# Moving the feed-forward operand differences of the seven-product scheme from the vector engine to the gpsimd engine, with the output-block release waits extended to match

A Trainium2 kernel in raw Bass, reviewed for correctness before it was run.

## The reference

~~~python
import math
import jax, jax.numpy as jnp
from jax import lax
import numpy as np
D_MODEL = 1024
BATCH = 1
SEQ = 1024
DEPTH = 2
CHUNK = 64
N_META = 16
N_A_LAYERS = DEPTH // 2
N_B_LAYERS = DEPTH - N_A_LAYERS
GDN_HEADS = 8
GDN_HEAD_DIM = 128
GDN_WIDTH = GDN_HEADS * GDN_HEAD_DIM
CONV_WIDTH = 4
SB_HEADS = 16
SB_HEAD_DIM = 64
SB_WIDTH = SB_HEADS * SB_HEAD_DIM
SB_BLOCK = 128
D_FF = -(-(8 * D_MODEL) // (3 * 256)) * 256
GDN_IN_COLS = 4 * GDN_WIDTH + 2 * GDN_HEADS
EPS = 1e-6
kernel_name = "yoco_gdn_stickbreaking_hybrid"
def rms_norm(x, g):
    xf = x.astype(jnp.float32)
    y = xf * lax.rsqrt(jnp.mean(xf * xf, axis=-1, keepdims=True) + EPS)
    return (y * g.astype(jnp.float32)).astype(x.dtype)
def l2_normalize(x):
    return x * lax.rsqrt(jnp.sum(x * x, axis=-1, keepdims=True) + EPS)
def causal_depthwise_conv(x, w):
    L = x.shape[1]
    xp = jnp.pad(x, ((0, 0), (CONV_WIDTH - 1, 0), (0, 0)))
    return sum(xp[:, i:i + L] * w[i] for i in range(CONV_WIDTH))
def gated_delta_chunked(q, k, v, g, beta):
    b, nh, L, dk = q.shape
    dv = v.shape[-1]
    n = L // CHUNK
    q = q.reshape(b, nh, n, CHUNK, dk) * (dk ** -0.5)
    k = k.reshape(b, nh, n, CHUNK, dk)
    v = v.reshape(b, nh, n, CHUNK, dv)
    g = g.reshape(b, nh, n, CHUNK)
    beta = beta.reshape(b, nh, n, CHUNK)
    G = jnp.cumsum(g, axis=-1)
    incl = jnp.tril(jnp.ones((CHUNK, CHUNK), dtype=bool))
    strict = jnp.tril(jnp.ones((CHUNK, CHUNK), dtype=bool), -1)
    diff = G[..., :, None] - G[..., None, :]
    decay = jnp.where(incl, jnp.exp(jnp.where(incl, diff, 0.0)), 0.0)
    kk = jnp.einsum('bhnid,bhnjd->bhnij', k, k)
    lower = jnp.eye(CHUNK, dtype=q.dtype) + jnp.where(strict, beta[..., :, None] * decay * kk, 0.0)
    rhs = jnp.concatenate([beta[..., None] * v, (beta * jnp.exp(G))[..., None] * k], axis=-1)
    sol = lax.linalg.triangular_solve(lower, rhs, left_side=True, lower=True, unit_diagonal=True)
    u_base = sol[..., :dv]
    w_corr = sol[..., dv:]
    attn = jnp.einsum('bhnid,bhnjd->bhnij', q, k) * decay
    q_dec = q * jnp.exp(G)[..., None]
    g_last = G[..., -1]
    k_dec = k * jnp.exp(g_last[..., None] - G)[..., None]
    def step(S, inp):
        u_b, w_c, a_c, qd, kd, gl = inp
        u = u_b - jnp.einsum('bhcd,bhde->bhce', w_c, S)
        o = jnp.einsum('bhcd,bhde->bhce', qd, S) + jnp.einsum('bhij,bhje->bhie', a_c, u)
        S = S * jnp.exp(gl)[..., None, None] + jnp.einsum('bhcd,bhce->bhde', kd, u)
        return S, o
    xs = tuple(jnp.moveaxis(t, 2, 0) for t in (u_base, w_corr, attn, q_dec, k_dec, g_last))
    S0 = jnp.zeros((b, nh, dk, dv), dtype=q.dtype)
    _, o = lax.scan(step, S0, xs)
    return jnp.moveaxis(o, 0, 2).reshape(b, nh, L, dv)
def gdn_mixer(h, w_in, conv_w, a_log, dt_bias, onorm_g, w_out):
    b, L, _ = h.shape
    proj = h @ w_in
    qkv = jax.nn.silu(causal_depthwise_conv(proj[..., :3 * GDN_WIDTH], conv_w)).astype(jnp.float32)
    gate = proj[..., 3 * GDN_WIDTH:4 * GDN_WIDTH].astype(jnp.float32)
    a_in = proj[..., 4 * GDN_WIDTH:4 * GDN_WIDTH + GDN_HEADS].astype(jnp.float32)
    b_in = proj[..., 4 * GDN_WIDTH + GDN_HEADS:].astype(jnp.float32)
    heads = lambda t: t.reshape(b, L, GDN_HEADS, GDN_HEAD_DIM).transpose(0, 2, 1, 3)
    q = l2_normalize(heads(qkv[..., :GDN_WIDTH]))
    k = l2_normalize(heads(qkv[..., GDN_WIDTH:2 * GDN_WIDTH]))
    v = heads(qkv[..., 2 * GDN_WIDTH:])
    g = (-jnp.exp(a_log.astype(jnp.float32)) * jax.nn.softplus(a_in + dt_bias.astype(jnp.float32))).transpose(0, 2, 1)
    beta = jax.nn.sigmoid(b_in).transpose(0, 2, 1)
    front = (-N_META) % CHUNK
    back = (-(front + L)) % CHUNK
    p4 = ((0, 0), (0, 0), (front, back), (0, 0))
    p3 = ((0, 0), (0, 0), (front, back))
    o = gated_delta_chunked(jnp.pad(q, p4), jnp.pad(k, p4), jnp.pad(v, p4), jnp.pad(g, p3), jnp.pad(beta, p3))
    o = o[:, :, front:front + L].transpose(0, 2, 1, 3)
    o = o * lax.rsqrt(jnp.mean(o * o, axis=-1, keepdims=True) + EPS) * onorm_g.astype(jnp.float32)
    o = o * jax.nn.silu(gate.reshape(b, L, GDN_HEADS, GDN_HEAD_DIM))
    return o.reshape(b, L, GDN_WIDTH).astype(h.dtype) @ w_out
def shared_kv(h, norm_g, w_kv):
    b, L, _ = h.shape
    kv = (rms_norm(h, norm_g) @ w_kv).astype(jnp.float32).reshape(b, L, 2, SB_HEADS, SB_HEAD_DIM)
    return kv[:, :, 0].transpose(0, 2, 1, 3), kv[:, :, 1].transpose(0, 2, 1, 3)
def sb_mixer(h, k_sh, v_sh, w_q, w_o):
    b, L, _ = h.shape
    q = (h @ w_q).astype(jnp.float32).reshape(b, L, SB_HEADS, SB_HEAD_DIM).transpose(0, 2, 1, 3)
    pad = (-L) % SB_BLOCK
    Lp = L + pad
    p4 = ((0, 0), (0, 0), (0, pad), (0, 0))
    q, k, v = jnp.pad(q, p4), jnp.pad(k_sh, p4), jnp.pad(v_sh, p4)
    nb = Lp // SB_BLOCK
    q_blocks = q.reshape(b, SB_HEADS, nb, SB_BLOCK, SB_HEAD_DIM).transpose(2, 0, 1, 3, 4)
    key_pos = jnp.arange(Lp)
    scale = SB_HEAD_DIM ** -0.5
    def one_block(args):
        q_blk, blk = args
        q_pos = blk * SB_BLOCK + jnp.arange(SB_BLOCK)
        visible = key_pos[None, :] < q_pos[:, None]
        z = jnp.einsum('bhqd,bhkd->bhqk', q_blk, k) * scale
        log_beta = jax.nn.log_sigmoid(z)
        log_keep = jnp.where(visible, log_beta - z, 0.0)
        log_w = log_beta + lax.cumsum(log_keep, axis=3, reverse=True) - log_keep
        w = jnp.where(visible, jnp.exp(log_w), 0.0)
        return jnp.einsum('bhqk,bhkd->bhqd', w, v)
    o = lax.map(one_block, (q_blocks, jnp.arange(nb)))
    o = o.transpose(1, 2, 0, 3, 4).reshape(b, SB_HEADS, Lp, SB_HEAD_DIM)[:, :, :L]
    o = o.transpose(0, 2, 1, 3).reshape(b, L, SB_WIDTH).astype(h.dtype)
    return o @ w_o
def swiglu(h, w_gate_up, w_down):
    gu = h @ w_gate_up
    return (jax.nn.silu(gu[..., :D_FF]) * gu[..., D_FF:]) @ w_down
def setup_inputs(seed: int = 0) -> dict:
    key = jax.random.key(seed)
    ks = jax.random.split(key, 20)
    f32 = jnp.float32
    dense = lambda k, shape, fan_in: jax.random.normal(k, shape, f32) * (fan_in ** -0.5)
    gain = lambda k, shape: 1.0 + 0.02 * jax.random.normal(k, shape, f32)
    dt = jnp.exp(jax.random.uniform(ks[5], (N_A_LAYERS, GDN_HEADS), f32, math.log(1e-3), math.log(1e-1)))
    return {
        "x": jax.random.normal(ks[0], (BATCH, SEQ, D_MODEL), f32),
        "meta_tokens": jax.random.normal(ks[1], (N_META, D_MODEL), f32),
        "gdn_norm_g": gain(ks[2], (N_A_LAYERS, D_MODEL)),
        "gdn_w_in": dense(ks[3], (N_A_LAYERS, D_MODEL, GDN_IN_COLS), D_MODEL),
        "gdn_conv_w": dense(ks[4], (N_A_LAYERS, CONV_WIDTH, 3 * GDN_WIDTH), CONV_WIDTH),
        "gdn_a_log": jnp.log(jax.random.uniform(ks[6], (N_A_LAYERS, GDN_HEADS), f32, 1.0, 16.0)),
        "gdn_dt_bias": dt + jnp.log(-jnp.expm1(-dt)),
        "gdn_onorm_g": gain(ks[7], (N_A_LAYERS, GDN_HEAD_DIM)),
        "gdn_w_out": dense(ks[8], (N_A_LAYERS, GDN_WIDTH, D_MODEL), GDN_WIDTH),
        "kv_norm_g": gain(ks[9], (D_MODEL,)),
        "w_kv": dense(ks[10], (D_MODEL, 2 * SB_WIDTH), D_MODEL),
        "sb_norm_g": gain(ks[11], (N_B_LAYERS, D_MODEL)),
        "sb_w_q": dense(ks[12], (N_B_LAYERS, D_MODEL, SB_WIDTH), D_MODEL),
        "sb_w_o": dense(ks[13], (N_B_LAYERS, SB_WIDTH, D_MODEL), SB_WIDTH),
        "ffn_norm_g": gain(ks[14], (DEPTH, D_MODEL)),
        "ffn_w_gate_up": dense(ks[15], (DEPTH, D_MODEL, 2 * D_FF), D_MODEL),
        "ffn_w_down": dense(ks[16], (DEPTH, D_FF, D_MODEL), D_FF),
        "final_norm_g": gain(ks[17], (D_MODEL,)),
    }
def reference(x, meta_tokens, gdn_norm_g, gdn_w_in, gdn_conv_w, gdn_a_log, gdn_dt_bias,
              gdn_onorm_g, gdn_w_out, kv_norm_g, w_kv, sb_norm_g, sb_w_q, sb_w_o,
              ffn_norm_g, ffn_w_gate_up, ffn_w_down, final_norm_g):
    b = x.shape[0]
    meta = jnp.broadcast_to(meta_tokens.astype(x.dtype)[None], (b, N_META, D_MODEL))
    h = jnp.concatenate([meta, x], axis=1)
    k_sh = None
    v_sh = None
    for layer in range(DEPTH):
        if layer < N_A_LAYERS:
            h = h + gdn_mixer(rms_norm(h, gdn_norm_g[layer]), gdn_w_in[layer], gdn_conv_w[layer],
                              gdn_a_log[layer], gdn_dt_bias[layer], gdn_onorm_g[layer], gdn_w_out[layer])
        else:
            j = layer - N_A_LAYERS
            h = h + sb_mixer(rms_norm(h, sb_norm_g[j]), k_sh, v_sh, sb_w_q[j], sb_w_o[j])
        h = h + swiglu(rms_norm(h, ffn_norm_g[layer]), ffn_w_gate_up[layer], ffn_w_down[layer])
        if layer == N_A_LAYERS - 1:
            k_sh, v_sh = shared_kv(h, kv_norm_g, w_kv)
    return rms_norm(h, final_norm_g)[:, N_META:]
_drawn_inputs = setup_inputs
def setup_inputs(seed=0):
    import zlib
    import numpy as np
    out = dict(_drawn_inputs(seed))
    spreads = {}
    factors = {'gdn_onorm_g': 4.438,
     'kv_norm_g': 5.395,
     'sb_norm_g': 8.0,
     'ffn_norm_g': 3.021,
     'final_norm_g': 2.872}
    for name, (base, spread) in spreads.items():
        noise = np.random.default_rng([zlib.crc32(name.encode()), seed]).standard_normal(out[name].shape)
        drawn = base * np.exp(spread * noise) if base else spread * noise
        out[name] = __import__('jax').numpy.asarray(drawn.astype(out[name].dtype))
    for name, factor in factors.items():
        out[name] = (out[name] * factor).astype(out[name].dtype)
    return out
~~~

## The kernel before

This version passed the check below.

Parts that the change does not touch are left out, as marked.

~~~python
import concourse.bass as bass
from concourse import mybir
from contextlib import ExitStack
F32 = mybir.dt.float32
F32R = mybir.dt.float32r
BF16 = mybir.dt.bfloat16
ALU = mybir.AluOpType
ACT = mybir.ActivationFunctionType
D = 1024
KT = D // 128
SEQ = 1024
META = 16
L = SEQ + META
GH, GD = 8, 128
FF = 2816
EPS = 1e-6
C = 104
NC = L // C
HG = 4
GW = HG * C
LEVELS = 7
BELOW = [(2, 4, 26, 2), (4, 8, 13, 4), (8, 16, 6, 8), (16, 32, 3, 16), (32, 40, 2, 32)]
WIDTH = [52, 52, 48, 48, 64]
TXW = 2 * C + 256
NEG = -1e30
LOG_EXP = "natural_log_exp_and_others"
QB = SEQ // 128
PAIRS = 8
ALL_CH = [(0, 348), (348, 346), (694, 346)]
SEQ_CH = [(META, 512), (META + 512, 512)]
SEQ_NCH = [(META + 256 * i, 256) for i in range(4)]
FG = FF // 256
# ... lines 33 to 42 left out
P_IN = Phase(32, 4, ALL_CH, None)
P_GO = Phase(8, 4, ALL_CH, P_IN)
P_KV = Phase(16, 4, ALL_CH, P_GO)
P_Q = Phase(8, 4, SEQ_CH, P_KV)
P_O = Phase(8, 4, SEQ_CH, P_Q)
TAKEN0 = {P_IN: 6, P_GO: 102, P_KV: 126, P_Q: 174, P_O: 190}
SMALL = 15
OUT_BANK = [0, 2, 0, 2, 4, 6, 0, 2]
# ... lines 51 to 54 left out
CONSTS = 3 + sum(3 if w > 1 << v else 1 for v in range(LEVELS) for _, _, w in level_blocks(1 << v))
UNITS = [(h, i) for big in (7, 6, 5, 4) for h in range(2) for i in (big, 7 - big)]
NU = len(UNITS)
TURNS = [[(0, 1)], [(0, 2)], [(0, 3)], [(0, 3), (3, 1)], [(0, 4), (4, 1)], [(0, 4), (4, 2)], [(0, 4), (4, 3)],
         [(0, 3), (3, 3), (6, 2)]]
V_PARTS = [(0, 4), (4, 4), (8, 1)]
V_SLOT = {9: 0, 10: 1, 11: 2}
# ... lines 62 to 75 left out
TURN_NO = turn_numbers()
# ... lines 77 to 82 left out
X_OF = [0, 4, 1, 2, 5, 3, 6]
GP = 2 * FG
DOWN_K = [(0, 4), (4, 4), (8, 3)]
NP = GP + 4 * len(DOWN_K)
RING = (4, 5)
STEPS = [(p, i) for i in (0, 2, 6, 1, 3, 4, 5) for p in range(2)] + [(p, i) for p in range(2, GP) for i in range(7)]
# ... lines 89 to 91 left out
STEP_NO = {s: n for n, s in enumerate(STEPS)}
LAST_STEP = [max(STEP_NO[p, i] for i in range(7)) for p in range(NP)]
BLOCKS = [(0, 0), (1, 0), (1, 1), (0, 1)]
KEPT = {0: 0, 1: 1, 6: 2, 3: 3, 2: 4, 4: 5, 5: 6}
# ... lines 96 to 101 left out
ADDS = [(p, i, w, r) for p, i in STEPS for w, r in adds(p, i)]
READ_FROM = [max([e + 1 for e in range(a) if ADDS[e][0] == v[0] and ADDS[e][2] == v[3]], default=0) for a, v in enumerate(ADDS)]
FIRST_ADD = {s: min([a for a, v in enumerate(ADDS) if v[:2] == s], default=None) for s in STEPS}
READ_OUT = [max([a + 1 for a, v in enumerate(ADDS) if STEP_NO[v[:2]] <= n], default=0) for n in range(len(STEPS))]
COMPLETE = {(p, b): max(a + 1 for a, v in enumerate(ADDS) if v[0] == p and v[2] == b) for p in range(NP) for b in BLOCKS}
COMPLETE_STEP = {(p, b): max(STEP_NO[v[:2]] for v in ADDS if v[0] == p and v[2] == b) for p in range(NP) for b in BLOCKS}
GATE_STEP = {k: 8 if k == (0, (0, 0)) else COMPLETE_STEP[k] for k in COMPLETE_STEP if k[0] < GP and k[0] % 2 == 0}
FINISH_AT = {}
# ... lines 110 to 116 left out
SUM_AT = {}
# ... lines 118 to 123 left out
SUM_NO = {s: n for n, s in enumerate([(0, 5), (0, 3), (1, 5), (1, 3), (0, 1), (1, 1), (0, 6), (1, 6)]
                                     + [s for n in sorted(SUM_AT) for s in SUM_AT[n]])}
INTO_NO = {s: n for n, s in enumerate([s for n in sorted(FINISH_AT) for s in FINISH_AT[n] if s[0] >= GP])}
TILE_ORDER = [0, 1, 2, 3, 4, 5, 7, 6]
# ... lines 128 to 139 left out
Y_AT = {len(STEPS) - 5: [0, 1], len(STEPS) - 3: [2, 3], len(STEPS) - 2: [4, 5]}
REFILL_AT = {STEP_NO[GP + 4 * c, 0] + (-2, -1, 1, 2, 4, 5, 7)[i]: (c, i) for c in range(len(DOWN_K)) for i in range(7)}
def trunk(nc, x, meta_tokens, gdn_norm_g, gdn_w_in, gdn_conv_w, gdn_a_log, gdn_dt_bias, gdn_onorm_g,
# ... lines 143 to 145 left out
    s_in = nc.dram_tensor("s_in", (NC, 128, 32 * C), F32).ap()
    s_kh = nc.dram_tensor("s_kh", (8, 128, L), F32).ap()
    s_kl = nc.dram_tensor("s_kl", (8, 128, L), F32).ap()
    s_dv = nc.dram_tensor("s_dv", (8, 128, L), F32).ap()
    s_g = nc.dram_tensor("s_g", (NC, 8, C), F32).ap()
    s_a = [nc.dram_tensor(f"s_a{i}", (FG, 7, 128, n // 2), F32).ap() for i, n in ((0, L), (1, SEQ))]
    s_qh = nc.dram_tensor("s_qh", (8, 128, SEQ), F32).ap()
    s_ql = nc.dram_tensor("s_ql", (8, 128, SEQ), F32).ap()
# ... lines 154 to 163 left out
    with ctx:
        def sem(name):
            return ctx.enter_context(nc.semaphore(name))
        def keep(name, shape, dt=F32):
            return ctx.enter_context(nc.sbuf_tensor(name, shape, dt))
# ... lines 169 to 173 left out
        CONV, GN, ON, KVN, SBN, FN, FIN = 0, 96, 104, 105, 113, 121, 137
        class Mill:
# ... lines 176 to 194 left out
            def q_full(self, q, k, kn):
                return self.QX3[:, k:k + kn, :] if q == 3 else self.QF[q][:, k:k + kn, 1, :]
            def out_block(self, p, b):
                return (self.ua if p % 2 else self.sg)[:, b[0], b[1], :]
            def parts(self, t):
# ... lines 200 to 219 left out
        for m in mills:
            with ExitStack() as a:
                def ff(name, shape, dt=F32):
                    return a.enter_context(nc.sbuf_tensor(f"{name}_{m.layer}", shape, dt))
                def operand(q):
                    with ExitStack() as b:
                        m.QP[q] = b.enter_context(nc.sbuf_tensor(f"QP{q}_{m.layer}", [128, 4, 2, m.hn], F32R))
                    with ExitStack() as b:
                        m.QF[q] = b.enter_context(nc.sbuf_tensor(f"QF{q}_{m.layer}", [128, 4, 2, m.hn], F32))
                    ff(f"q_space{q}", [128, 8 * m.hn])
                if m.layer:
                    with ExitStack() as b:
                        gB1 = b.enter_context(nc.sbuf_tensor("gB1", [128, D], F32))
                        fo1 = b.enter_context(nc.sbuf_tensor("fo1", [128, 4, D], F32))
                        fsq1 = b.enter_context(nc.sbuf_tensor("fsq1", [128, 8], F32))
# ... lines 235 to 240 left out
                with ExitStack() as b:
                    m.QL3 = b.enter_context(nc.sbuf_tensor(f"QL3_{m.layer}", [128, 4, m.hn], F32R))
# ... lines 243 to 257 left out
                if m.layer:
                    m.sums = [m.sg[:, 0, 1, :], m.sg[:, 1, 1, :]]
                    m.sum_of = m.sums
                    with ExitStack() as b:
                        m.square = b.enter_context(nc.sbuf_tensor("sqt1", [128, m.hn], F32))
# ... lines 263 to 269 left out
        with ExitStack() as a:
            a.enter_context(nc.sbuf_tensor("y_pad", [128, 19168], F32))
            YB = a.enter_context(nc.sbuf_tensor("YB", [128, 2, 2, L], F32R))
            kraw, kWL, kWH = [None] * 4, [None] * 4, [None] * 4
            def kv_slot(s):
                with ExitStack() as b:
                    kraw[s] = b.enter_context(nc.sbuf_tensor(f"kraw{s}", [128, D], F32))
                kWL[s] = a.enter_context(nc.sbuf_tensor(f"kWL{s}", [128, D], F32R))
                kWH[s] = a.enter_context(nc.sbuf_tensor(f"kWH{s}", [128, D], F32R))
            kv_slot(0)
            kv_slot(1)
            a.enter_context(nc.sbuf_tensor("k_pad", [128, 64], F32))
            YA = a.enter_context(nc.sbuf_tensor("YA", [128, 6, 2, L], F32R))
# ... lines 283 to 288 left out
        with ExitStack() as a:
            def over_x(name, shape, dt=F32):
                return a.enter_context(nc.sbuf_tensor(name, shape, dt))
            with ExitStack() as b:
                xin = b.enter_context(nc.sbuf_tensor("xin", [128, 9, D], F32))
                prow = b.enter_context(nc.sbuf_tensor("prow", [128, 128], F32))
                prow2 = b.enter_context(nc.sbuf_tensor("prow2", [24, 128], F32))
                sqx = b.enter_context(nc.sbuf_tensor("sqx", [128, D], F32))
            with ExitStack() as b:
                b.enter_context(nc.sbuf_tensor("xpad", [128, KT, L], F32))
                obuf = b.enter_context(nc.sbuf_tensor("obuf", [128, 2, L], F32))
                cin = b.enter_context(nc.sbuf_tensor("cin", [128, L + 3], F32))
                cac = b.enter_context(nc.sbuf_tensor("cac", [128, L], F32))
                rsA = b.enter_context(nc.sbuf_tensor("rsA", [128, L], F32))
                abT = b.enter_context(nc.sbuf_tensor("abT", [128, L], F32))
                alog = b.enter_context(nc.sbuf_tensor("alog", [C, 8], F32))
                dtb = b.enter_context(nc.sbuf_tensor("dtb", [C, 8], F32))
                t80 = [b.enter_context(nc.sbuf_tensor(f"t80_{i}", [C, NC, 8], F32)) for i in range(3)]
                gts = b.enter_context(nc.sbuf_tensor("gts", [C, NC, 8], F32))
                gT = b.enter_context(nc.sbuf_tensor("gT", [8 * NC, C], F32))
            with ExitStack() as b:
                raw45 = [b.enter_context(nc.sbuf_tensor(f"raw{s}", [128, D], F32)) for s in (4, 5)]
# ... lines 311 to 314 left out
            AH = over_x("AH", [128, 2, L], F32R)
            AL = over_x("AL", [128, 2, L], F32R)
            with ExitStack() as b:
                b.enter_context(nc.sbuf_tensor("sqb_pad", [128, 64], F32))
                sqb = b.enter_context(nc.sbuf_tensor("sqb", [128, 2, KT, 348], F32))
        with ExitStack() as a:
            def att_x(name, shape, dt=F32):
                return a.enter_context(nc.sbuf_tensor(name, shape, dt))
# ... lines 323 to 332 left out
        with ExitStack() as a:
            def head_only(name, shape):
                return a.enter_context(nc.sbuf_tensor(name, shape, F32))
# ... lines 336 to 338 left out
            EG = [head_only(f"EG{g}", [128, GW]) for g in range(2)]
            sq = [head_only(f"sq{g}", [128, 2, GW]) for g in range(2)]
            rr = head_only("rr", [128, 2, GW])
            KQ = [head_only(f"KQ{g}", [128, HG, 2, C]) for g in range(2)]
            onx = head_only("onx", [128, KT, L])
        XH = keep("XH", [128, KT, L], F32R)
        XL = keep("XL", [128, KT, L], F32R)
        with ExitStack() as a:
            rs = a.enter_context(nc.sbuf_tensor("rs", [128, L], F32))
            sqa = a.enter_context(nc.sbuf_tensor("sqa", [128, L], F32))
            sqt = a.enter_context(nc.sbuf_tensor("sqt", [128, 512], F32))
        with ExitStack() as a:
            def gdn_const(name, shape, dt=F32):
                return a.enter_context(nc.sbuf_tensor(name, shape, dt))
# ... lines 353 to 361 left out
        with ExitStack() as a:
            def att(name, shape, dt=F32):
                return a.enter_context(nc.sbuf_tensor(name, shape, dt))
# ... lines 365 to 370 left out
            PB = [att("PB0", [128, 1152]), None]
# ... lines 372 to 385 left out
        with ExitStack() as a:
            def core(name, shape, dt=F32):
                return a.enter_context(nc.sbuf_tensor(name, shape, dt))
# ... lines 389 to 399 left out
            LT = pair("LT", [C, 5 * 256 + 160])
# ... lines 401 to 407 left out
            M = pair("M", [C, GW])
            TX = pair("TX", [128, TXW])
            X5 = pair("X5", [C, 256])
            MB = pair("MB", [C, 256])
            Ru = pair("Ru", [C, 512])
            S = pair("S", [128, 512])
# ... lines 414 to 419 left out
        with ExitStack() as a:
            raw = [a.enter_context(nc.sbuf_tensor(f"raw{s}", [128, D], F32)) for s in range(4)] + raw45
        WL = [keep(f"WL{s}", [128, D], F32R) for s in range(4)] + WL45
        WH = [keep(f"WH{s}", [128, D], F32R) for s in range(4)] + WH45
        raw, WL, WH = raw + kraw, WL + kWL, WH + kWH
        YH = keep("YH", [128, KT, L], F32R)
        YL = keep("YL", [128, KT, L], F32R)
        PS = ctx.enter_context(nc.psum_tensor("PS", [128, 8, 512], F32))
# ... lines 428 to 447 left out
        SQ_END, R_END = 43, 7
# ... lines 449 to 477 left out
        for m in mills:
            (m.f_sum, m.f_hi, m.f_lo, m.f_mm, m.f_t, m.f_d, m.f_s, m.f_g, m.f_r, m.f_a, m.f_x, m.f_h, m.q_a, m.q_b, m.q_c, m.q_lo,
             m.q_t, m.q_p, m.q_g, m.d_hi, m.d_lo, m.st_a, m.st_b, m.st_c, m.st_d) = (next(spare) for _ in range(25))
            m.x_raw = [next(spare) for _ in range(7)]
            m.f_raw = [next(spare) for _ in range(2)]
        def out_free(m, p, b):
            n = BLOCKS.index(b)
            if p < 2:
                return [(ss_r, R0[P_O] + 2)] if m.layer and p == 0 and b[1] else []
            if p <= GP + 1:
                g = p // 2
                if p % 2 == 0:
                    return [since(m.f_a, 4 * (g - 1) + n + 1) if n in (1, 3) else since(m.st_c, 16 * g)]
                return [since({0: m.st_a, 1: m.st_d, 2: m.st_b, 3: m.st_d}[n], 16 * g)]
            return [since(m.f_h, INTO_NO[p - 2, n] + 1)]
        def step_done(p, i):
            return STEP_NO[p, i] + 1
        t_load = [sem("t_load0"), sem("t_load1")]
        (t_vload, t_hi, t_lo, t_zero, t_z, t_kp, t_km, t_p, t_tr, t_ca, t_pv, t_ot, t_oh, t_ol) = (
            sem(f"t_{n}") for n in "vload hi lo zero z kp km p tr ca pv ot oh ol".split())
        PSf = PS[:, :, :].rearrange("p b n -> p (b n)")
        def keys_of(j):
            return (KL0, KH0, QS0) if j == 0 else (set_o if j % 2 else set_e)
        PARTS = [2] * 8 + [1] * 8 + [2] * 8
# ... lines 502 to 520 left out
        TILES = [(0, META, 8)] + [(META + 128 * t, 128, t) for t in range(8)]
        IN_JOBS = [(h, s) for h in range(GH) for s in range(3)] + [(h, 3) for h in range(GH)]
        QKV = 3 * GH
        GO_ORDER = [(0, 0), (1, 0), (0, 1), (1, 1), (2, 0), (2, 1), (3, 0), (3, 1), (0, 2), (1, 2), (2, 2), (3, 2)] + [(l, ch) for l in range(4, 8) for ch in range(3)]
        GO_BANK = [6, 7, 2, 3, 0, 1, 6, 7, 4, 5] + [i % 6 for i in range(8, 10)] + [i % 6 for i in range(12, 24)]
        GO_PREV = [max([v for v in range(i) if GO_BANK[v] == GO_BANK[i]], default=-1) for i in range(24)]
        PLACE = {P_GO: {lc: i for i, lc in enumerate(GO_ORDER)},
                 P_O: {(l, ch): 2 * l + ch for l in range(8) for ch in range(2)}}
        X_GROUP = [0, 0, 1, 1, 2, 2, 2, 3, 3]
        ON_POOL = (2, 4, 6, 8)
        OPENED = {(0, 0): 1, (1, 0): 2, (0, 1): 3, (1, 1): 4, (0, 2): 5, (1, 2): 6}
        Y_NEED = [(3, 1), (4, 3), (5, 4)]
        @block.sync
        def _(sp):
# ... lines 535 to 600 left out
            def raw_pair(m, p):
                if p < GP:
                    g, up = divmod(p, 2)
                    c0 = FF * up + 256 * g
                    sp.dma_start(m.RAW[p % 2][:, :, :], w_gu[m.layer][:, :, c0:c0 + 256]).then_inc(m.f_raw[p % 2][0], 16)
                else:
                    c, j = divmod(p - GP, 4)
                    k0, kn = DOWN_K[c]
                    sp.dma_start(m.RAW[p % 2][:, 0:2 * kn, :], w_dk[m.layer][:, 2 * k0:2 * k0 + 2 * kn, 256 * j:256 * j + 256]).then_inc(m.f_raw[p % 2][0], 16)
# ... lines 610 to 614 left out
            def keep_first(m, g):
                sp.wait_ge(*since(m.f_a, 4 * g + 2))
                sp.dma_start(kept(m, g, 0, 2), m.ua[:, :, 0, :]).then_inc(m.st_a[0], 16)
            def keep_rest(m, g):
                sp.wait_ge(*since(m.f_a, 4 * g + 3))
                sp.dma_start(kept(m, g, 2, 1), m.ua[:, 1, 1:2, :]).then_inc(m.st_b[0], 16)
                sp.wait_ge(*since(m.f_x, 4 * g + 2))
                sp.dma_start(kept(m, g, 3, 2), m.sg[:, :, :, :].rearrange("p m h n -> p (m h) n")[:, 0:4:3, :]).then_inc(m.st_c[0], 16)
                sp.wait_ge(*since(m.f_x, 4 * g + 4))
                sp.dma_start(kept(m, g, 5, 2), m.ua[:, :, :, :].rearrange("p m h n -> p (m h) n")[:, 1:3, :]).then_inc(m.st_d[0], 16)
            def refill(m, c, i):
                k0, kn = DOWN_K[c]
                q = X_OF[i]
                sp.wait_ge(*since(m.f_mm, step_done(GP + 4 * c - 1, i)))
                sp.wait_ge(*since({0: m.st_a, 1: m.st_a, 6: m.st_b, 2: m.st_c, 3: m.st_c, 4: m.st_d, 5: m.st_d}[q], 16 * (k0 + kn)))
                sp.dma_start(m.q_full(q, 0, kn), s_a[m.layer][k0:k0 + kn, KEPT[q]].rearrange("g p n -> p g n")).then_inc(m.x_raw[i][0], 16)
            def loads(m):
                for p in range(NP):
                    if p % 2 == 0 and 2 <= p <= GP:
                        keep_rest(m, p // 2 - 1)
                    chunk = (p + 1 - GP) // 4 if p + 1 >= GP and (p + 1 - GP) % 4 == 0 and p + 1 < NP else None
                    if chunk is not None:
                        refill(m, chunk, 0)
# ... lines 638 to 640 left out
                    if chunk is not None:
                        for i in range(2, 7):
                            refill(m, chunk, i)
                    if p % 2 and p < GP:
                        keep_first(m, p // 2)
            for l in range(4):
# ... lines 647 to 659 left out
            weight(P_KV, 2)
            sp.wait_ge(*since(m.f_mm, len(STEPS)))
            weight(P_KV, 3)
            plain(P_KV, 4)
# ... lines 664 to 666 left out
            def load_pair(j):
                KL, KH, QS = keys_of(j)
# ... lines 669 to 702 left out
            loads(mills[1])
            sp.wait_ge(*since(mills[1].f_mm, len(STEPS)))
            sp.dma_start(gB1[:, :], final_norm_g.rearrange("(a n) -> a n", a=1).broadcast_to([128, D])).then_inc(c_dt, 16)
            for t in range(QB):
# ... lines 707 to 713 left out
        def _(pool):
# ... lines 715 to 750 left out
            for i in ON_POOL:
                t0, n, _ = TILES[i]
                pool.wait_ge(y_hi, i + 1)
                pool.tensor_tensor(YL[:, :, t0:t0 + n], hT[:, :, t0:t0 + n], YH[:, :, t0:t0 + n].bitcast(F32),
                                   ALU.subtract).then_inc(y_lp, 1)
            def squares(h, g):
                pool.wait_ge(c_load, 16 * (h + 1))
# ... lines 758 to 855 left out
            for g in range(2):
                pool.wait_ge(x_hi, 3 + g)
                pool.tensor_tensor(XL[:, HG * g:HG * g + HG, t0:t0 + n], onx[:, HG * g:HG * g + HG, t0:t0 + n],
                                   XH[:, HG * g:HG * g + HG, t0:t0 + n].bitcast(F32), ALU.subtract).then_inc(x_lp, 1)
            def mill(m):
                def weight_sum(p, i):
# ... lines 862 to 865 left out
                    elif i == 3:
                        pool.wait_ge(*since(m.f_sum, SUM_NO[p, 5] + 1))
                        out, a, b, op = a21, a21, a11, ALU.subtract
                    elif i == 1:
                        pool.wait_ge(*since(m.f_sum, SUM_NO[p, 3] + 1))
                        pool.wait_ge(*since(m.f_lo, step_done(p, 0)))
                        out, a, b, op = a11, m.weight_block(p, 5), a11, ALU.subtract
                    else:
                        pool.wait_ge(*since(m.f_sum, SUM_NO[p, 1] + 1))
                        pool.wait_ge(*since(m.f_lo, step_done(p, 2)))
                        out, a, b, op = m.weight_block(p, 6), m.weight_block(p, 2), a11, ALU.subtract
                    pool.tensor_tensor(out, a, b, op).then_inc(m.f_sum[0], 1)
                def gate_scaled(p, n):
                    g, b = p // 2, BLOCKS[n]
                    pool.wait_ge(*since(m.f_g, 4 * g + n + 1))
                    pool.tensor_tensor(m.out_block(p, b), m.out_block(p, b), m.factor(b[1]), ALU.mult).then_inc(m.f_r[0], 1)
                def activated(p, n):
                    g, b = p // 2, BLOCKS[n]
                    pool.wait_ge(*since(m.f_d, COMPLETE[p, b]))
                    pool.wait_ge(*since(m.f_r, 4 * g + n + 1))
                    pool.tensor_tensor(m.out_block(p, b), m.out_block(p, b), m.out_block(p - 1, b), ALU.mult).then_inc(m.f_a[0], 1)
                def into_stream(p, n):
                    b = BLOCKS[n]
                    c, j = divmod(p - GP, 4)
                    pool.wait_ge(*since(m.f_d, COMPLETE[p, b]))
                    if c:
                        pool.wait_ge(*since(m.f_h, INTO_NO[p - 4, n] + 1))
                    dst = m.half_stream(2 * j + b[0], b[1])
                    pool.tensor_tensor(dst, dst, m.out_block(p, b), ALU.add).then_inc(m.f_h[0], 1)
                ph = m.before
                for l in range(8):
# ... lines 897 to 900 left out
                    if l < 4:
                        pool.wait_ge(taken, m.ready(l))
                        pool.tensor_tensor(m.q_full(3, l, 1)[:, 0, :], m.half_stream(l, 1), m.half_stream(l, 0), ALU.subtract).then_inc(m.q_p[0], 1)
                    for p, i in {3: [(0, 5), (0, 3)], 4: [(1, 5), (1, 3)], 5: [(0, 1)], 6: [(1, 1)]}.get(l, []):
                        weight_sum(p, i)
# ... lines 906 to 908 left out
                pool.wait_ge(*since(m.q_t, 4))
                pool.tensor_tensor(m.q_full(2, 0, 4), m.q_full(2, 0, 4), m.q_full(4, 0, 4), ALU.subtract).then_inc(m.q_p[0], 1)
                for n in range(4, len(STEPS) + 4):
                    for p, i in SUM_AT.get(n, []):
                        weight_sum(p, i)
                    for p, b in FINISH_AT.get(n, []):
                        if p >= GP:
                            into_stream(p, b)
                        elif p % 2:
                            activated(p, b)
                        else:
                            gate_scaled(p, b)
            mill(mills[0])
            def store(l):
                m, b, n = l % 8, l % 2, L if l < 16 else SEQ
                pool.wait_ge(t_lo, l + 1)
                if l // 8 != 1:
                    pool.dma_start((s_kh, None, s_qh)[l // 8][m], partH[b][:, 0:n].bitcast(F32)).then_inc(stored[b], 16)
                    pool.dma_start((s_kl, None, s_ql)[l // 8][m], partL[b][:, 0:n].bitcast(F32)).then_inc(stored[b], 16)
                else:
# ... lines 929 to 957 left out
        def _(act):
# ... lines 959 to 1176 left out
            def stream_high(t):
                m, p = mills[0], GP + 8 + t // 2
                act.wait_ge(*since(m.f_h, INTO_NO[p, 2 if t % 2 else 3] + 1))
                if t < 2:
                    act.wait_ge(*since(m.f_mm, step_done(NP - 1, 0)))
                elif t < 4:
                    act.wait_ge(*since(m.f_lo, len(STEPS)))
                elif t < 6:
                    act.wait_ge(*since(m.f_mm, step_done(NP - 1, 2)))
                else:
                    act.wait_ge(*since(m.f_mm, len(STEPS)))
                act.activation(y_high(t), hT[:, t, :], ACT.Copy).then_inc(y_hi, 1)
            def mill(m):
# ... lines 1190 to 1200 left out
                def first_sum(p):
                    act.wait_ge(*since(m.f_mm, step_done(p, 0)))
                    for w in out_free(m, p, (1, 0)):
                        act.wait_ge(*w)
                    act.activation(m.parts(m.out_block(p, (1, 0))), m.acc(STEP_NO[p, 0]), ACT.Copy).then_inc(m.f_t[0], 1)
                def gated(p, n):
                    act.wait_ge(*since(m.f_s, 4 * (p // 2) + n + 1))
                    act.activation(m.out_block(p, BLOCKS[n]), m.out_block(p, BLOCKS[n]), ACT.Silu).then_inc(m.f_g[0], 1)
                def refill_high(c, i):
                    act.wait_ge(*since(m.x_raw[i], 16 * (c + 1)))
# ... lines 1211 to 1383 left out
        def _(dve):
            def lo(s, count):
                dve.wait_ge(w_hi, count)
                dve.tensor_tensor(WL[s][:, :], raw[s][:, :], WH[s][:, :].bitcast(F32), ALU.subtract).then_inc(w_lo, 1)
            def gain(s, col, count):
                dve.wait_ge(raw_in[s], count)
                dve.tensor_tensor(slot3(raw[s]), slot3(raw[s]), pvec[:, col:col + KT].unsqueeze(2).broadcast_to([128, KT, 128]),
                                  ALU.mult).then_inc(w_gain, 1)
            def low(i):
                t0, n, _ = TILES[i]
                dve.wait_ge(y_hi, i + 1)
                dve.tensor_tensor(YL[:, :, t0:t0 + n], hT[:, :, t0:t0 + n], YH[:, :, t0:t0 + n].bitcast(F32),
                                  ALU.subtract).then_inc(y_lo, 1)
            for i, (t0, n, _) in enumerate(TILES):
                dve.wait_ge(x_tr, 2 * i + (2 if i < 2 else 4))
# ... lines 1399 to 1471 left out
            def first_differences(h, g):
# ... lines 1473 to 1476 left out
                for i in range(HG):
                    y = dve.scalar_tensor_tensor(dec[g][:, i * C:(i + 1) * C], gBc[0:C, HG * g + i, :],
                                                 sm[:, h, HG * g + i:HG * g + i + 1], negm[:, :], ALU.subtract, ALU.add)
                if h == 0:
                    y.then_inc(dm0, 1)
# ... lines 1482 to 1531 left out
            def differences(h, g):
                if h:
                    first_differences(h, g)
                dve.tensor_tensor(kdx[g][:, :].unsqueeze(2), gBc[0:C, HG * g:HG * g + HG, C - 1:C],
                                  sm[:, h, HG * g:HG * g + HG].unsqueeze(2), ALU.subtract).then_inc(cs["dm"][g], 1)
            def scores(h, g):
                b0, p = (4 if g else 6), h % 2
# ... lines 1539 to 1583 left out
            def residue(t, g):
                dve.wait_ge(cs["ks"][g], t + 1)
                dve.wait_ge(cs["vt"][g], t + 1)
                if t:
                    dve.wait_ge(cs["sp"][g], t)
                dve.tensor_tensor(Ru[g][:, :], V[t % 2][g][:, :], PS[0:C, 4 + g, :], ALU.subtract).then_inc(cs["r"][g], 1)
            def updates(t, g):
                dve.wait_ge(cs["up"][g], t + 1)
# ... lines 1592 to 1611 left out
            def low(ch, g):
                t0, n = ALL_CH[ch]
                dve.wait_ge(x_hi, 2 * ch + g + 1)
                dve.tensor_tensor(XL[:, HG * g:HG * g + HG, t0:t0 + n], onx[:, HG * g:HG * g + HG, t0:t0 + n],
                                  XH[:, HG * g:HG * g + HG, t0:t0 + n].bitcast(F32), ALU.subtract).then_inc(x_lo, 1)
            for c in range(-1, NC + 1):
                levels, t, h = 0 <= c < NC, c - 1, c + 1
# ... lines 1619 to 1687 left out
            def stream_low(t):
                dve.wait_ge(y_hi, Y0[P_KV] + TILE_ORDER.index(t) + 1)
                dve.tensor_tensor(y_low(t), hT[:, t, :], y_high(t).bitcast(F32), ALU.subtract).then_inc(y_lo, 1)
            def mill(m):
                ph = m.before
                def block_low(n):
                    p, i = STEPS[n]
                    kn = tiles_of(p)
                    dve.wait_ge(*since(m.f_hi, n + 1))
                    dve.tensor_tensor(m.RL[n % m.ring][:, 0:kn, :], m.weight_block(p, i), m.RH[n % m.ring][:, 0:kn, :].bitcast(F32),
                                      ALU.subtract).then_inc(m.f_lo[0], 1)
                def gained_low(q, k, t, h, high, count):
                    dve.wait_ge(*since(high, count))
                    dve.scalar_tensor_tensor(m.q_low(q, k, 1)[:, 0, :], m.half_stream(t, h), m.gain_of(t),
                                             m.q_high(q, k, 1)[:, 0, :].bitcast(F32), ALU.mult, ALU.subtract).then_inc(m.q_lo[0], 1)
                def gained_less(q, k, t, h, less):
                    dve.scalar_tensor_tensor(m.q_full(q, k, 1)[:, 0, :], m.half_stream(t, h), m.gain_of(t),
                                             m.q_full(less, k, 1)[:, 0, :], ALU.mult, ALU.subtract).then_inc(m.q_t[0], 1)
                def whole_low(q, high, count):
                    dve.wait_ge(*since(high, count))
                    dve.tensor_tensor(m.q_low(q, 0, 4), m.q_full(q, 0, 4), m.q_high(q, 0, 4).bitcast(F32), ALU.subtract).then_inc(m.q_lo[0], 1)
                def evict(n):
                    p, i = STEPS[n]
                    z = m.acc(n)
                    for j, (w, r) in enumerate(adds(p, i)):
# ... lines 1713 to 1719 left out
                        if not any(ADDS[e][0] == p and ADDS[e][2] == w for e in range(a)):
                            for free in out_free(m, p, w):
                                dve.wait_ge(*free)
                        dve.tensor_tensor(m.parts(m.out_block(p, w)), z, m.parts(m.out_block(p, r)), ALU.add).then_inc(m.f_d[0], 1)
                def scaled(p, n):
                    b = BLOCKS[n]
                    dve.wait_ge(*since(m.f_d, COMPLETE[p, b]))
                    if p == 0:
                        dve.wait_ge(r_r, R0[ph] + b[1] + 1)
                    dve.tensor_tensor(m.out_block(p, b), m.out_block(p, b), m.factor(b[1]), ALU.mult).then_inc(m.f_s[0], 1)
                def down_operands(g):
                    p = 2 * g + 1
                    b11, b12, b21, b22 = (m.out_block(p, b) for b in ((0, 0), (0, 1), (1, 0), (1, 1)))
                    dve.wait_ge(*since(m.f_a, 4 * g + 4))
                    dve.tensor_tensor(m.out_block(p - 1, (1, 1)), b12, b22, ALU.subtract).then_inc(m.f_x[0], 1)
                    dve.tensor_tensor(m.out_block(p - 1, (0, 0)), b12, b11, ALU.subtract).then_inc(m.f_x[0], 1)
                    dve.wait_ge(*since(m.f_x, 4 * g + 2))
                    dve.tensor_tensor(b12, b22, m.out_block(p - 1, (0, 0)), ALU.subtract).then_inc(m.f_x[0], 1)
                    dve.wait_ge(*since(m.f_x, 4 * g + 3))
                    dve.wait_ge(*since(m.st_a, 16 * (g + 1)))
                    dve.tensor_tensor(b21, b21, b12, ALU.subtract).then_inc(m.f_x[0], 1)
                def refill_low(c, i):
                    kn = DOWN_K[c][1]
                    dve.wait_ge(*since(m.d_hi, 7 * c + i + 1))
                    dve.tensor_tensor(m.q_low(X_OF[i], 0, kn), m.q_full(X_OF[i], 0, kn), m.q_high(X_OF[i], 0, kn).bitcast(F32),
                                      ALU.subtract).then_inc(m.d_lo[0], 1)
                def residual(l, ch):
                    t0, n = ph.chunks[ch]
                    place = PLACE[ph][l, ch]
                    dve.wait_ge(mm_chunk, ph.mm0 + place + 1)
# ... lines 1750 to 1773 left out
                for n in range(1, len(STEPS) + 1):
# ... lines 1775 to 1779 left out
                            gained_less(5, k, 4 + k, 0, 4)
                        dve.wait_ge(*since(m.q_p, 5))
                        dve.wait_ge(*since(m.q_t, 8))
                        whole_low(4, m.q_b, 4)
                    evict(n - 1)
                    for p in range(0, GP, 2):
                        for b in range(4):
                            if GATE_STEP[p, BLOCKS[b]] == n - 1:
                                scaled(p, b)
                    p, i = STEPS[n - 1]
                    if i == 0 and p % 2 == 0 and 2 <= p <= GP:
                        down_operands(p // 2 - 1)
                    if n == 6:
                        whole_low(2, m.q_c, 5)
                    if n == 8:
                        whole_low(5, m.q_c, 6)
                    if n == 9:
                        whole_low(3, m.q_c, 7)
                    if n in REFILL_AT:
                        refill_low(*REFILL_AT[n])
                    if m.layer == 0 and n in Y_AT:
                        for t in Y_AT[n]:
                            stream_low(t)
                    if m.layer == 0 and n == len(STEPS) - 1:
                        gain(6, KVN, 16 * (P_KV.slot0[0] + 1))
            def result(t):
# ... lines 1806 to 1816 left out
            def scan(U):
                n = z_place(U)[1]
                dve.wait_ge(t_km, U + 1)
                P = P_of(U)[:, 0:n][:, ::-1]
                dve.tensor_tensor_scan(P, P, P, 1.0, ALU.mult, ALU.bypass).then_inc(t_p, 1)
            def low_part(l):
# ... lines 1823 to 1826 left out
                if l // 8 == 1:
                    dve.wait_ge(taken, TAKEN0[P_KV] + 3 * (l + 1))
                    d = partL[b][:, :].bitcast(F32)
                    dve.tensor_tensor(d[:, 1:L], x[:, 0:L - 1], x[:, 1:L], ALU.subtract)
                    dve.tensor_scalar(d[:, 0:1], x[:, 0:1], -1.0, None, ALU.mult)
                    dve.tensor_copy(bias[:, m, 0, :], x[:, 0:SEQ].rearrange("p (i q) -> p i q", q=128)[:, :, 127])
                    dve.tensor_copy(bias[:, m, 1, :], x[:, META:L].rearrange("p (i q) -> p i q", q=128)[:, :, 127]).then_inc(t_lo, 1)
                else:
                    dve.wait_ge(t_hi, l + 1 if l < 8 else l - 7)
                    dve.tensor_tensor(partL[b][:, 0:n], x, partH[b][:, 0:n].bitcast(F32), ALU.subtract).then_inc(t_lo, 1)
            def project():
                lo(6, P_KV.job0 + 1)
# ... lines 1839 to 1883 left out
            def pair_result(j):
                dve.wait_ge(t_oh, j + 1)
                dve.tensor_tensor(XL[:, j, META:L], oT[:, :], XH[:, j, META:L].bitcast(F32), ALU.subtract).then_inc(t_ol, 1)
            for unit in range(2, PAIRS * NU):
                j, u = divmod(unit, NU)
# ... lines 1889 to 1897 left out
            for ch in (1, 0):
# ... lines 1899 to 1901 left out
                dve.tensor_tensor(XL[:, PAIRS - 1, cols], oT[:, 512 * ch:512 * ch + 512], XH[:, PAIRS - 1, cols].bitcast(F32),
                                  ALU.subtract).then_inc(t_ol, 1)
            mill(mills[1])
            for t in range(QB):
                result(t)
        @block.tensor
        def _(pe):
# ... lines 1909 to 2304 left out
            def scores(U):
                j, u = divmod(U, NU)
                h, i = UNITS[u]
                KL, KH, QS = keys_of(j)
# ... lines 2309 to 2335 left out
            def turn(U, g):
# ... lines 2337 to 2343 left out
                P = P_of(U)
# ... lines 2345 to 2379 left out
            def project():
# ... lines 2381 to 2392 left out
                for l in range(P_KV.jobs + P_Q.jobs):
# ... lines 2394 to 2404 left out
                    if l < 2:
                        pe.wait_ge(*since(mills[0].f_d, READ_OUT[len(STEPS) - 2 + l]))
                    if l == 0:
                        for ch, (t0, n) in enumerate(ph.chunks):
# ... lines 2409 to 2428 left out
            def final(t):
                b = OUT_BANK[t]
                pe.wait_ge(*since(mills[1].f_h, 4 * (NP - GP)))
                if t:
                    v = max(i for i in range(t) if OUT_BANK[i] == b) if b in OUT_BANK[:t] else None
# ... lines 2434 to 2457 left out
_INS = ["x", "meta_tokens", "gdn_norm_g", "gdn_w_in", "gdn_conv_w", "gdn_a_log", "gdn_dt_bias", "gdn_onorm_g",
        "gdn_w_out", "kv_norm_g", "w_kv", "sb_norm_g", "sb_w_q", "sb_w_o", "ffn_norm_g", "ffn_w_gate_up",
        "ffn_w_down", "final_norm_g"]
def kernel(**inputs):
# ... lines 2462 to 2467 left out
    for name in _INS:
        a = _np.ascontiguousarray(inputs[name])
        arrays[f"in_{name}"] = a
        args.append(nc.dram_tensor(f"in_{name}", a.shape, _mybir.dt.from_np(a.dtype), kind="ExternalInput").ap())
    out = nc.dram_tensor("out_0", (1, SEQ, D), _mybir.dt.float32, kind="ExternalOutput").ap()
# ... lines 2473 to 2476 left out
~~~

## The change

In each feed-forward group, four subtractions turn the activated blocks into the operands that the down projection later reloads. The change takes `down_operands` off the vector engine, which also evicts every product but the first of each pair. It places the four subtractions on the gpsimd queue, directly after the last `activated` block of the group. The vector engine's own waits on `f_x` no longer separate these subtractions from the next pair's evictions, so `out_free` now also returns waits on `f_x`.

~~~diff
--- before.py
+++ after.py
@@ -486,10 +486,10 @@
                 return [(ss_r, R0[P_O] + 2)] if m.layer and p == 0 and b[1] else []
             if p <= GP + 1:
                 g = p // 2
                 if p % 2 == 0:
-                    return [since(m.f_a, 4 * (g - 1) + n + 1) if n in (1, 3) else since(m.st_c, 16 * g)]
-                return [since({0: m.st_a, 1: m.st_d, 2: m.st_b, 3: m.st_d}[n], 16 * g)]
+                    return [since(m.f_a, 4 * (g - 1) + n + 1)] if n in (1, 3) else [since(m.st_c, 16 * g), since(m.f_x, 4 * (g - 1) + 3)]
+                return [since({0: m.st_a, 1: m.st_d, 2: m.st_b, 3: m.st_d}[n], 16 * g), since(m.f_x, 4 * (g - 1) + 4)]
             return [since(m.f_h, INTO_NO[p - 2, n] + 1)]
         def step_done(p, i):
             return STEP_NO[p, i] + 1
         t_load = [sem("t_load0"), sem("t_load1")]
@@ -883,8 +883,19 @@
                     g, b = p // 2, BLOCKS[n]
                     pool.wait_ge(*since(m.f_d, COMPLETE[p, b]))
                     pool.wait_ge(*since(m.f_r, 4 * g + n + 1))
                     pool.tensor_tensor(m.out_block(p, b), m.out_block(p, b), m.out_block(p - 1, b), ALU.mult).then_inc(m.f_a[0], 1)
+                def down_operands(g):
+                    p = 2 * g + 1
+                    b11, b12, b21, b22 = (m.out_block(p, b) for b in ((0, 0), (0, 1), (1, 0), (1, 1)))
+                    pool.wait_ge(*since(m.f_a, 4 * g + 4))
+                    pool.tensor_tensor(m.out_block(p - 1, (1, 1)), b12, b22, ALU.subtract).then_inc(m.f_x[0], 1)
+                    pool.tensor_tensor(m.out_block(p - 1, (0, 0)), b12, b11, ALU.subtract).then_inc(m.f_x[0], 1)
+                    pool.wait_ge(*since(m.f_x, 4 * g + 2))
+                    pool.tensor_tensor(b12, b22, m.out_block(p - 1, (0, 0)), ALU.subtract).then_inc(m.f_x[0], 1)
+                    pool.wait_ge(*since(m.f_x, 4 * g + 3))
+                    pool.wait_ge(*since(m.st_a, 16 * (g + 1)))
+                    pool.tensor_tensor(b21, b21, b12, ALU.subtract).then_inc(m.f_x[0], 1)
                 def into_stream(p, n):
                     b = BLOCKS[n]
                     c, j = divmod(p - GP, 4)
                     pool.wait_ge(*since(m.f_d, COMPLETE[p, b]))
@@ -915,8 +926,10 @@
                         if p >= GP:
                             into_stream(p, b)
                         elif p % 2:
                             activated(p, b)
+                            if b == 3:
+                                down_operands(p // 2)
                         else:
                             gate_scaled(p, b)
             mill(mills[0])
             def store(l):
@@ -1726,19 +1739,8 @@
                     dve.wait_ge(*since(m.f_d, COMPLETE[p, b]))
                     if p == 0:
                         dve.wait_ge(r_r, R0[ph] + b[1] + 1)
                     dve.tensor_tensor(m.out_block(p, b), m.out_block(p, b), m.factor(b[1]), ALU.mult).then_inc(m.f_s[0], 1)
-                def down_operands(g):
-                    p = 2 * g + 1
-                    b11, b12, b21, b22 = (m.out_block(p, b) for b in ((0, 0), (0, 1), (1, 0), (1, 1)))
-                    dve.wait_ge(*since(m.f_a, 4 * g + 4))
-                    dve.tensor_tensor(m.out_block(p - 1, (1, 1)), b12, b22, ALU.subtract).then_inc(m.f_x[0], 1)
-                    dve.tensor_tensor(m.out_block(p - 1, (0, 0)), b12, b11, ALU.subtract).then_inc(m.f_x[0], 1)
-                    dve.wait_ge(*since(m.f_x, 4 * g + 2))
-                    dve.tensor_tensor(b12, b22, m.out_block(p - 1, (0, 0)), ALU.subtract).then_inc(m.f_x[0], 1)
-                    dve.wait_ge(*since(m.f_x, 4 * g + 3))
-                    dve.wait_ge(*since(m.st_a, 16 * (g + 1)))
-                    dve.tensor_tensor(b21, b21, b12, ALU.subtract).then_inc(m.f_x[0], 1)
                 def refill_low(c, i):
                     kn = DOWN_K[c][1]
                     dve.wait_ge(*since(m.d_hi, 7 * c + i + 1))
                     dve.tensor_tensor(m.q_low(X_OF[i], 0, kn), m.q_full(X_OF[i], 0, kn), m.q_high(X_OF[i], 0, kn).bitcast(F32),
@@ -1785,11 +1787,8 @@
                     for p in range(0, GP, 2):
                         for b in range(4):
                             if GATE_STEP[p, BLOCKS[b]] == n - 1:
                                 scaled(p, b)
-                    p, i = STEPS[n - 1]
-                    if i == 0 and p % 2 == 0 and 2 <= p <= GP:
-                        down_operands(p // 2 - 1)
                     if n == 6:
                         whole_low(2, m.q_c, 5)
                     if n == 8:
                         whole_low(5, m.q_c, 6)
~~~

## The check

The check is the build for the chip, then a run in the instruction-level simulator with its race detector on. The run must end, and the outputs must be finite and agree with the reference within bounds. The ways it can end:

A. it passes
B. a data race: two accesses to the same memory (SBUF, PSUM or DRAM) that nothing orders, a PSUM bank conflict among them
C. a semaphore race: a wait that different increments can meet, or an increment or clear that is not ordered with a wait and can change what the wait sees
D. deadlock or hang: instructions wait on each other for ever, whether the build finds the cycle, the simulator stops, or the run times out
E. NaN or inf turns up in an output or on the way
F. wrong values: finite, but they differ from the reference by more than the check allows
G. a read of memory that was never written or still holds another tile's data, or an access out of bounds
H. the build refuses the kernel: no space, an operand or instruction that the hardware rules do not allow, or a check of the builder such as low-precision accumulation
I. the chip stops the program with an error

## The review, before the run

Notation: `sg` holds even pairs, `ua` holds odd pairs, and group g is pairs 2g and 2g+1. The four subtractions write sg(1,1), sg(0,0), ua(0,1) and ua(1,0), and raise `f_x` to 4g+1 through 4g+4.

**Reuse of `sg` by pair 2g+2.**
- The third subtraction reads sg(0,0). Vector program order used to protect that read; the writer is now on another engine. That order held because the wait for `f_x` 4g+3 stood in the vector queue ahead of the overwrite.
- For n = 0 and 2, `out_free` returns `since(m.st_c, 16 * g), since(m.f_x, 4 * (g - 1) + 3)`. With g one higher, that value is exactly the third subtraction of the previous group.
- sg(1,1) is only written by the first subtraction and read by the store, so `st_c` covers it.
- sg(1,0) and sg(0,1) are not touched by the moved code, so the `f_a` wait still suffices.

**Reuse of `ua` by pair 2g+3.** Each block waits for its store and for `f_x` at 4(g-1)+4. All four reads and writes of the previous group are then finished, including the reads of b11 and b22, which `st_a` and `st_b` alone would not cover. Pairs 22 and 23 take the same branch with g = 11 and wait for 43 and 44 of the 44 increments. Later pairs use `f_h`.

**Callers.** `first_sum` and `evict` both iterate over the returned list, so two entries work. Both branches return a list.

**Inside the gpsimd queue.**
- Subtractions one and two overwrite sg blocks that `activated` read; `f_a` at 4g+4 orders this.
- The third overwrites b12, read by the first two, after `f_x` 4g+2.
- The fourth reads b12 after 4g+3, and overwrites b21 after `st_a` 16(g+1).
- Vector adds that read these blocks as sources precede the four `COMPLETE` waits already passed.

**Placement.** `if b == 3` must follow n = 0, 1 and 2, or the wait on `f_a` 4g+4 would block its own producer. `keep_rest` stores block n = 2 on `f_a` 4g+3 and `keep_first` stores n = 0 and 1 on 4g+2. The passing version therefore already needed n = 3 last. `b` is an index, as `into_stream(p, b)` and `BLOCKS[n]` show.

**Deadlock: the place deserving the least trust.**
- The new blocking point is gpsimd waiting for `st_a` before its later weight sums.
- `keep_first(g)` needs `f_a` 4g+2, which gpsimd has already given, and the preceding sync instructions.
- The raw load there is not fully shown. `RAW` has two slots, so a load at this point should need at most pair 2g+1's weight blocks consumed. That precedes the evictions which `activated` waited for.
- At pair 21 the chunk 0 refills also stand before `keep_first(10)`. They need steps of pair 21 done and stores of four groups (64), all available by then.
- `keep_rest(g)` already depended on this gpsimd position through `f_a` 4g+4, so that edge is not new. The vector queue now waits later than before, which loosens the cycle.

**Lost implicit ordering.** The vector engine no longer waits for `f_a` 4g+4 and `st_a` after step (2g+2, 0). Its writes into `sg` and `ua` carry explicit waits. `refill_low` is ordered by `d_hi`, and `scaled` by its own `f_d`. No visible code relied on the removed waits for `f_a` 4g+4 and `st_a`.

**Semaphore.** All 4 × 11 increments per layer now come from gpsimd alone, in order. The sync waits (4g+2, 4g+4) keep their meaning. `f_x` is a recycled semaphore. Its first new increment follows a whole pair of products, and so should follow the earlier phase's waits.

**Legality and numerics.** The operands are fp32 blocks in SBUF with no PSUM, and gpsimd already runs the same `tensor_tensor` form on them. The Trainium skill's GPSIMD reference says consecutive instructions do not order its cores across partitions; here the operands share partitions and the dependent steps wait. The arithmetic is unchanged. The removed `p, i` assignment has no later use in the visible part of the loop.

Chances: A 88, B 4, C 2, D 4, E 0.5, F 0.5, G 0.5, H 0.5, I 0.

Forecast: A

## The result

The version passed the check. It also gave the right result on a Trainium2 chip.

## An earlier try

An earlier version of this change failed with a data race:

~~~text
RaceCondition: Single-core race (core 0)
WRITE(sg_0) without proper synchronization with prior op READ(sg_0) which is Pool instruction #357, but this WRITE is only synchronized with Pool instructions through #356.
Prior Instruction I-1802 :  PL TensorTensor wait:S[c_up0]>=12 out=[dt.float32@ua_0_set+520:[[2080, 128], [1, 520]]] in=[dt.float32@ua_0_set+1560:[[2080, 128], [1, 520]], dt.float32@sg_0_set:[[2080, 128], [1, 520]]] op=AluOpType.subtract  update:S[c_up0]++1
Current Instruction I-11006 : DVE TensorTensor wait:S[c_m01]>=26 out=[dt.float32@sg_0_set:[[2080, 128], [1, 520]]] in=[dt.float32@PS_set+1024:[[4096, 128], [512, 2], [1, 260]], dt.float32@sg_0_set+1040:[[2080, 128], [1, 520]]] op=AluOpType.add  update:S[c_tr1]++1
~~~

From that version to this one:

~~~diff
--- before.py
+++ after.py
@@ -481,20 +481,20 @@
             m.x_raw = [next(spare) for _ in range(7)]
             m.f_raw = [next(spare) for _ in range(2)]
         def out_free(m, p, b):
             n = BLOCKS.index(b)
             if p < 2:
                 return [(ss_r, R0[P_O] + 2)] if m.layer and p == 0 and b[1] else []
             if p <= GP + 1:
                 g = p // 2
                 if p % 2 == 0:
-                    return [since(m.f_a, 4 * (g - 1) + n + 1) if n in (1, 3) else since(m.st_c, 16 * g)]
-                return [since({0: m.st_a, 1: m.st_d, 2: m.st_b, 3: m.st_d}[n], 16 * g)]
+                    return [since(m.f_a, 4 * (g - 1) + n + 1)] if n in (1, 3) else [since(m.st_c, 16 * g), since(m.f_x, 4 * (g - 1) + 3)]
+                return [since({0: m.st_a, 1: m.st_d, 2: m.st_b, 3: m.st_d}[n], 16 * g), since(m.f_x, 4 * (g - 1) + 4)]
             return [since(m.f_h, INTO_NO[p - 2, n] + 1)]
         def step_done(p, i):
             return STEP_NO[p, i] + 1
         t_load = [sem("t_load0"), sem("t_load1")]
         (t_vload, t_hi, t_lo, t_zero, t_z, t_kp, t_km, t_p, t_tr, t_ca, t_pv, t_ot, t_oh, t_ol) = (
             sem(f"t_{n}") for n in "vload hi lo zero z kp km p tr ca pv ot oh ol".split())
         PSf = PS[:, :, :].rearrange("p b n -> p (b n)")
         def keys_of(j):
             return (KL0, KH0, QS0) if j == 0 else (set_o if j % 2 else set_e)
~~~

## Which parts matter

Each of these was run through the same check:

- the change without its part at lines 490 to 491 (from `return [since(m.f_a, 4 * (g - 1) + n + 1) if n in (1, 3) else since(m.`) of the kernel before: failed with a data race ("RaceCondition: Single-core race (core 0) / WRITE(sg_0) without proper synchronization with prior op READ(sg_0) which is Pool instruction #357, but this WRITE is only synchronized with Pool instructions through #356. / Prior Instruction I-1802 :  PL TensorTensor wait:S[c_up0]>=12 out=[dt.float32@ua_0_set+520:[[2080, 128], [1, 520]]] in=[dt.float32@ua_0_set+1560:[[2080, 128], [1, 520]], dt.float32@sg_0_set:[[2080, 128], [1, 520]]] op=AluOpType.subtract  update:S[c_up0]++1")
- the change without its part at lines 1730 to 1740 (from `def down_operands(g):`) of the kernel before: passed the check

## Why

**The read of `sg(0,0)` by the third subtraction.** This was the riskiest place, and the runs decide it.

- The third subtraction, `pool.tensor_tensor(b12, b22, m.out_block(p - 1, (0, 0)), ALU.subtract)`, reads sg(0,0). The next even pair's eviction on the vector engine overwrites that block.
- Before the change both were vector instructions. `down_operands` was called after the eviction of step (2g+2, 0), ahead of the first vector add into sg(0,0), so the vector queue's own wait for `f_x` 4g+3, ahead of the fourth subtraction, protected the read.
- After the move, the old wait on `st_c` reaches only part of the way. `keep_rest` issues that store after `sp.wait_ge(*since(m.f_x, 4 * g + 2))`, so `st_c` proves that the first two subtractions are done and says nothing of the third.
- The earlier try shows this gap to the instruction: the write of `sg_0` was "only synchronized with Pool instructions through #356", while the read was #357. The printed operands match: #357 writes `ua_0_set+520`, which is ua(0,1), and reads `ua_0_set+1560`, ua(1,1), and `sg_0_set`, sg(0,0).
- Leaving out the `out_free` lines gave the same race. With `since(m.f_x, 4 * (g - 1) + 3)` the version passed. Here g belongs to the overwriting pair, so the value is the third increment of the previous group. A value one lower would prove no more than `st_c` does (not run).

**The other three `sg` blocks.** sg(1,1) is written by the first subtraction and then only stored, so `st_c` already covers it. The f_x entry for n = 2 therefore looks like surplus. sg(1,0) and sg(0,1) are not used by the subtractions, and their `f_a` waits stay enough.

**The `ua` blocks.** `st_d` is raised after f_x 4g+4, so it covers ua(1,0) and ua(0,1). The stores behind `st_a` and `st_b` are issued after `f_a` waits and before any wait on that group's f_x, so they do not cover the reads of ua(0,0) and ua(1,1). The added `since(m.f_x, 4 * (g - 1) + 4)` does. For pairs before the down projection the vector queue has already passed f_x 4g+3 at sg(0,0), so the odd entry may be redundant there. The two lines were left out only together, so no run separates them.

**Order inside the gpsimd queue.** The first two subtractions wait for `f_a` 4g+4, all four `activated` blocks of the group. The third overwrites b12 after f_x 4g+2, when both earlier readers are done. The fourth reads b12 after 4g+3 and overwrites b21 after `st_a` 16(g+1), when `keep_first` has stored it. Dropping the `f_a` wait or an f_x wait would leave same-engine hazards resting on queue order alone, and dropping the `st_a` wait would leave the overwrite of b21 unordered with the read by `keep_first`'s store (not run).

**Deadlock.** In the sync queue `keep_first(g)` stands at pair 2g+1 and `keep_rest(g)` at pair 2g+2. In the gpsimd queue the `activated` blocks n = 0 and 1 come first, then n = 2 and 3, then the subtractions. The fourth subtraction waits for `st_a`. Its holder, `keep_first(g)`, waits for f_a 4g+2, which gpsimd raised earlier. `keep_rest(g)` waits for f_x 4g+2 and 4g+4 but stands after `keep_first(g)`, so it cannot hold `st_a` back. The raw loads in between are partly in left-out lines; the passing run shows that they cause no hang.

**Removal of the old code.** Keeping the vector copy of `def down_operands(g):` also passed. Its call is gone, so that copy never runs, and deleting it is cleanup.

**Not settled.** No run shows whether each new entry is needed alone, or what happens if the old call stays beside the new one.

## On a chip

This version also gave the right result on a Trainium2 chip, which is evidence for the schedule that ran. A simulator pass does not by itself show how the gpsimd cores overlap: the Trainium skill's GPSIMD Engine Reference says consecutive Pool instructions are no barrier between cores, and here the code's `f_a` and `f_x` waits separate the dependent steps.

## The review in hindsight

The forecast was right. The deciding step was to see that a protection was lost ("Vector program order used to protect that read; the writer is now on another engine"; what protected it was the vector queue's own wait for `f_x` 4g+3 ahead of the eviction) and to match the new count to the reader: "that value is exactly the third subtraction of the previous group". The earlier try failed at that very read.

The `ua` paragraph says that `st_a` and `st_b` "alone would not cover" the reads of b11 and b22. That holds, but it did not go on to notice that the vector queue has usually passed f_x 4g+3 at sg(0,0) already, so the odd entry may add little. The forecast did not depend on it.

## What to carry to other kernels

When instructions move from one engine to another, list every buffer they read as well as write, and find the later overwrite that the waits in the old engine's queue kept behind them. A store's semaphore vouches for the store's own read and for what its queue had waited for before issuing it, not for a reader that may come later. Here it stood one subtraction short of the last reader, and the race detector reported exactly that gap. Wait for the count of the last reader as well as for the store, and express that count in the overwriting trip's index, as `4 * (g - 1) + 3` does here.
